# A change to a kernel

A Trainium2 kernel in Tile. Each change is traced through the code before it is run; then its result is given, and at the end why.

## The inputs

From the reference program:

~~~python
D_MODEL = 1024
BATCH = 1
SEQ = 1024
DEPTH = 2
DEC_BATCH = 1
DEC_SEQ = 64
PAST_LEN = 512
CHUNK = 64
Q_BLOCK = 128
N_EVEN = (DEPTH + 1) // 2
N_ODD = DEPTH // 2
EPS = 1e-6
SB_HEADS = 8
SB_DIM = 64
SB_WIDTH = SB_HEADS * SB_DIM
HG_HEADS = 4
HG_DK = 128
HG_DV = 128
HG_KW = HG_HEADS * HG_DK
HG_VW = HG_HEADS * HG_DV
EVEN_SPLITS = (SB_WIDTH, 2 * SB_WIDTH, 3 * SB_WIDTH, 3 * SB_WIDTH + HG_KW,
               3 * SB_WIDTH + 2 * HG_KW, 3 * SB_WIDTH + 2 * HG_KW + HG_VW)
EVEN_IN = 3 * SB_WIDTH + 2 * HG_KW + 2 * HG_VW
EVEN_OUT = SB_WIDTH + HG_VW
LRU_WIDTH = D_MODEL
LRU_BLOCKS = 8
LRU_BLK = LRU_WIDTH // LRU_BLOCKS
CONV_W = 4
C_SCALE = 8.0
D_FF = -(-8 * D_MODEL // (3 * 256)) * 256
N_MOD = 6
kernel_name = "hybrid_stickbreak_hgrn2_rglru_stream_step"
f32 = jnp.float32
~~~

The reference program's inputs, by name, type and shape:

~~~text
x_prompt: float32 [1, 1024, 1024]
x_sample: float32 [1, 64, 1024]
cache_sb_k: float32 [1, 1, 512, 8, 64]
cache_sb_v: float32 [1, 1, 512, 8, 64]
state_hgrn: float32 [1, 1, 4, 128, 128]
state_conv: float32 [1, 1, 3, 1024]
state_lru: float32 [1, 1, 1024]
c_prompt: float32 [1, 1024]
c_sample: float32 [1, 1024]
norm_mix: float32 [2, 1024]
norm_ffn: float32 [2, 1024]
w_ada: float32 [2, 1024, 6144]
b_ada: float32 [2, 6144]
w_in_even: float32 [1, 1024, 3584]
w_out_even: float32 [1, 1024, 1024]
hg_gnorm: float32 [1, 512]
hg_lb_logits: float32 [3, 512]
w_in_odd: float32 [1, 1024, 2048]
conv_w: float32 [1, 4, 1024]
conv_b: float32 [1, 1024]
lru_wa: float32 [1, 8, 128, 128]
lru_ba: float32 [1, 1024]
lru_wx: float32 [1, 8, 128, 128]
lru_bx: float32 [1, 1024]
lru_lambda: float32 [1, 1024]
w_out_odd: float32 [1, 1024, 1024]
ffn_wg: float32 [2, 1024, 2816]
ffn_wu: float32 [2, 1024, 2816]
ffn_wd: float32 [2, 2816, 1024]
final_norm: float32 [1024]
~~~

## The kernel

This version passes the check below. Parts that the changes do not touch are left out, as marked.

~~~python
from contextlib import ExitStack
import numpy as np
import concourse.bass as bass
import concourse.tile as tile
from concourse import mybir
from concourse._compat import with_exitstack
F32 = mybir.dt.float32
F32R = mybir.dt.float32r
U8 = mybir.dt.uint8
AF = mybir.ActivationFunctionType
ALU = mybir.AluOpType
P = 128
NP_ = 1024
NS = 64
NT = NP_ + NS
KD = 8
FF = 22
EPS = 1e-6
CH = [(0, 384), (384, 384), (768, 320)]
RNG = [[(0, 384, 0)], [(384, 384, 0)], [(768, 256, 0), (1024, 64, 1)]]
LEVELS = (1, 2, 4, 8, 16, 32)
SOON = 4000
V_NORM, V_LB, V_GN, V_CW, V_CB, V_BA, V_BX, V_LAM, V_BADA, V_H0, V_CV, V_END = (
    0, 40, 52, 56, 88, 96, 104, 112, 120, 216, 224, 248)
@with_exitstack
def hybrid_encoder(ctx: ExitStack, tc: tile.TileContext, I, O):
    nc = tc.nc
    V, S, G, PE = nc.vector, nc.scalar, nc.gpsimd, nc.tensor
    dma = nc.sync.dma_start
    const = ctx.enter_context(tc.tile_pool(name="const", bufs=1))
    unit = ctx.enter_context(tc.tile_pool(name="unit", bufs=8))
    wp = ctx.enter_context(tc.tile_pool(name="wp", bufs=2))
    psum = ctx.enter_context(tc.tile_pool(name="psum", bufs=2, space=bass.MemoryType.PSUM))
    dram = ctx.enter_context(tc.tile_pool(name="dram", bufs=1, space=bass.MemoryType.DRAM))
    def phase_pool(name):
        return tc.tile_pool(name=name, bufs=1, reuse_waits="tile")
    def soon():
        return tc.high_priority(offset=SOON)
    def bank(tag):
        return psum.tile([P, 512], F32, name="ps_" + tag, tag=tag, bufs={"mm": 2, "z": 2, "t": 2, "o": 2}[tag])
    def u(tag, dt=F32, name=None):
        return unit.tile([P, NT], dt, name=name or "u" + tag, tag="u" + tag)
    def split(src, hi, lo, lo_eng=None):
        S.copy(hi, src)
        (lo_eng or G).tensor_sub(lo, src, hi.bitcast(F32))
    def raw_tile():
        return wp.tile([P, 1024], F32, name="w_raw", tag="w_raw")
    def load_w(src, pool=None, tag="w"):
        pool = pool or wp
        raw = raw_tile()
        dma(raw, src)
        hi = pool.tile([P, 1024], F32R, name="w_hi", tag=tag + "_hi", bufs=2)
        lo = pool.tile([P, 1024], F32R, name="w_lo", tag=tag + "_lo", bufs=2)
        with soon():
            split(raw, hi, lo)
        return hi, lo
    def passes(w, h, k):
        hi, lo = w
        return ((hi, h[0][k]), (hi, h[1][k]), (lo, h[0][k]))
    def gemm_chunk(w, h, consume, ci, ks):
        c0, n = CH[ci]
        ps = bank("mm")
        last = 3 * len(ks) - 1
        i = 0
        for k in ks:
            for a, b in passes(w, h, k):
                PE.matmul(ps[:, :n], a[:, k * P:(k + 1) * P], b[:, c0:c0 + n], start=(i == 0), stop=(i == last))
                i += 1
        with soon():
            consume(ci, c0, n, ps[:, :n])
    def gemm(w, h, consume, ks=range(KD)):
        for ci in range(3):
            gemm_chunk(w, h, consume, ci, ks)
    def gemm_group(blocks, h):
        for ci in range(3):
            for w, consume in blocks:
                gemm_chunk(w, h, consume, ci, range(KD))
    vec = const.tile([P, V_END], F32, name="vec")
    c_sb = const.tile([P, KD, 2], F32, name="c_sb")
    ident = const.tile([P, P], F32, name="ident")
    masks = const.tile([P, 6, P], U8, name="masks")
    causal = const.tile([P, P], F32, name="causal")
    strict = const.tile([P, P], F32, name="strict")
    ones = const.tile([P, P], F32, name="ones")
    eps = const.tile([P, 1], F32, name="eps")
    sc = const.tile([P, KD, 2], F32, name="sc")
    mods = [const.tile([P, 48, 2], F32, name=f"mods{l}") for l in range(2)]
    scale = [[const.tile([P, KD, 2], F32, name=f"scale{l}{i}") for i in range(2)] for l in range(2)]
    dma(c_sb, I["cT"])
    dma(vec, I["vecs"])
    G.memset(ones, 1.0)
    G.memset(eps, EPS)
    S.activation(sc, c_sb, AF.Sigmoid)
    V.tensor_mul(sc, sc, c_sb)
    def load_consts():
        dma(ident, I["ident"])
        dma(causal, I["causal"])
        dma(strict, I["strict"])
        mraw = raw_tile()
        dma(mraw[:, :768], I["masks"])
        V.tensor_copy(masks.rearrange("p a b -> p (a b)"), mraw[:, :768])
    def mod(l, i):
        return mods[l][:, i * KD:(i + 1) * KD, :]
    def finish_mods(l, i, j0=0, j1=KD):
        m = mods[l][:, i * KD + j0:i * KD + j1, :]
        b = vec[:, V_BADA + l * 48 + i * KD + j0:V_BADA + l * 48 + i * KD + j1]
        V.tensor_add(m, m, b.unsqueeze(2).to_broadcast([P, j1 - j0, 2]))
        if i in (2, 5):
            V.tensor_scalar_add(m, m, 1.0)
        if i in (1, 4):
            w = i // 3
            g = vec[:, V_NORM + (2 * l + w) * KD + j0:V_NORM + (2 * l + w) * KD + j1]
            V.scalar_tensor_tensor(scale[l][w][:, j0:j1, :], m, 1.0, g.unsqueeze(2).to_broadcast([P, j1 - j0, 2]),
                                   ALU.add, ALU.mult)
    def mods_pe(t):
        raw = raw_tile()
        dma(raw, I["ada0"][t])
        ps = bank("o")
        for k in range(KD):
            PE.matmul(ps[:, :2], raw[:, k * P:(k + 1) * P], sc[:, k, :], start=(k == 0), stop=(k == KD - 1))
        V.tensor_copy(mods[0][:, t, :], ps[:, :2])
    def load_cbc(pool, tag, v0, k0, nk):
        t = pool.tile([P, 2, nk], F32, name="cbc", tag=tag)
        dma(t, I["cT2"][:, k0:k0 + nk].partition_broadcast(P))
        for v in range(2):
            sg = raw_tile()
            S.activation(sg[:, :nk], t[:, v, :], AF.Sigmoid)
            V.tensor_mul(t[:, v, :], t[:, v, :], sg[:, :nk])
        return t
    def mods_dve(dst, row, cb, junk, k0, nk):
        raw = raw_tile()
        dma(raw[:, :nk], I["adaT"][row][:, k0:k0 + nk])
        for v in range(2):
            V.scalar_tensor_tensor(junk(), raw[:, :nk], 1.0, cb[:, v, :], ALU.mult, ALU.mult,
                                   accum_out=dst[:, v:v + 1])
    def slots(pool, tag, bufs, n, per, width=384):
        box = []
        def get():
            i = len(box) % (n * per)
            if len(box) < n * per and i % per == 0:
                get.tiles.append(pool.tile([P, per, width], F32, name="ntmp", tag=tag, bufs=bufs))
            box.append(0)
            return get.tiles[i // per][:, i % per, :]
        get.tiles = []
        return get
    def norm_stats(ci, x, tmp):
        c0, n = CH[ci]
        accs = [tmp()[:, :n], tmp()[:, :n]]
        for k in range(KD):
            xs = x[k][:, c0:c0 + n]
            e = 1 if k in (1, 4, 7) else 0
            if k < 2:
                S.activation(accs[e], xs, AF.Square)
            else:
                sq = tmp()[:, :n]
                S.activation(sq, xs, AF.Square)
                (G if e else V).tensor_add(accs[e], accs[e], sq)
        ps = bank("o")
        for e in range(2):
            PE.matmul(ps[:, :n], ones, accs[e], start=(e == 0), stop=(e == 1))
        rs = tmp()[:, :n]
        S.activation(rs, ps[:, :n], AF.Sqrt, bias=eps, scale=1.0 / 1024)
        V.reciprocal(rs, rs)
        return rs
    def norm_apply(ci, k, x, rs, l, w, h, tmp):
        c0, n = CH[ci]
        v = tmp()[:, :n]
        V.tensor_mul(v, x[k][:, c0:c0 + n], rs)
        for r0, rn, b in RNG[ci]:
            o = r0 - c0
            V.tensor_scalar(v[:, o:o + rn], v[:, o:o + rn], scale[l][w][:, k, b:b + 1],
                            mods[l][:, (3 * w) * KD + k, b:b + 1], ALU.mult, ALU.add)
        split(v, h[0][k][:, c0:c0 + n], h[1][k][:, c0:c0 + n])
    def new_h(hi_tag, lo_tag):
        return [u(hi_tag, F32R, "h_hi") for _ in range(KD)], [u(lo_tag, F32R, "h_lo") for _ in range(KD)]
    def norm_into(l, w, hi_tag, lo_tag, x, tmp):
        box = []
        def after(ci):
            if not box:
                box.append(new_h(hi_tag, lo_tag))
            rs = norm_stats(ci, x, tmp)
            for k in range(KD):
                norm_apply(ci, k, x, rs, l, w, box[0], tmp)
        return box, after
    def project(ws, hs, x, gate, after=None):
        nk = len(ws)
        for ci, (c0, n) in enumerate(CH):
            for m in range(KD):
                ps = bank("z" if m % 2 else "t")
                i = 0
                for (whi, wlo), (hhi, hlo) in zip(ws, hs):
                    for a, b in ((whi, hhi), (whi, hlo), (wlo, hhi)):
                        PE.matmul(ps[:, :n], a[:, m * P:(m + 1) * P], b[:, c0:c0 + n],
                                  start=(i == 0), stop=(i == 3 * nk - 1))
                        i += 1
                with soon():
                    for r0, rn, b in RNG[ci]:
                        V.scalar_tensor_tensor(x[m][:, r0:r0 + rn], ps[:, r0 - c0:r0 - c0 + rn], gate[:, m, b:b + 1],
                                               x[m][:, r0:r0 + rn], ALU.mult, ALU.add)
            if after is not None:
                after(ci)
    def ffn(l, x, h, fp, after, extra=None):
        pend = []
        def down(fs, aft=None):
            ws = [load_w(I["wd"][l, f], fp, "wd") for f, _ in fs]
            project(ws, [hh for _, hh in fs], x, mod(l, 5), aft)
        def gate_up(f, wx=None):
            sg = {}
            hid = [None, None]
            def gate_c(ci, c0, n, ps):
                sg[ci] = fp.tile([P, 384], F32, name="sg", bufs=6 if f < 2 else 6)
                S.activation(sg[ci][:, :n], ps, AF.Silu)
            def up_c(ci, c0, n, ps):
                if hid[0] is None:
                    hid[:] = [fp.tile([P, NT], F32R, name="hid_hi", bufs=3), fp.tile([P, NT], F32R, name="hid_lo", bufs=3)]
                t = sg[ci][:, :n]
                V.tensor_mul(t, t, ps)
                split(t, hid[0][:, c0:c0 + n], hid[1][:, c0:c0 + n], V)
            pool, tag = (fp, "wd") if wx else (None, "w")
            wg = load_w(I["wg"][l, f], pool, tag)
            wu = load_w(I["wu"][l, f], pool, tag)
            return [(wg, gate_c), (wu, up_c)], (f, hid)
        b0, p0 = gate_up(0)
        b1, p1 = gate_up(1, True)
        gemm_group(b0 + b1, h)
        pend += [p0, p1]
        for f in range(2, FF):
            blocks, p = gate_up(f)
            for w, consume in blocks:
                gemm(w, h, consume)
            pend.append(p)
            if len(pend) == 3:
                down(pend[:2])
                pend = pend[2:]
            if extra:
                extra(f)
        down(pend, after)
    o_dram = dram.tile([KD, P, NT], F32, name="o_dram")
    wi = I["w_in_even"]
    with phase_pool("mix") as mp:
        def sm(shape, name, dt=F32):
            return mp.tile(shape, dt, name=name, tag="sm", bufs=5)
        ntmp = lambda: sm([P, 384], "ntmp")
        btmp = slots(mp, "W", 4, 3, 5)
        x = [u("A", name="x") for _ in range(KD)]
        for c0, n in CH:
            for k in range(KD):
                dma(x[k][:, c0:c0 + n], I["xT"][:, k, c0:c0 + n])
        rs = [norm_stats(ci, x, ntmp) for ci in range(3)]
        h = new_h("B", "C")
        first = [wi[4], wi[8]]
        ws = []
        banks = {}
        for k in range(KD):
# ... lines 255 to 258 left out
            for ci in range(3):
                norm_apply(ci, k, x, rs[ci], 0, 0, h, btmp)
            if k == 0:
                ws = [load_w(s_) for s_ in first]
                for bi in range(2):
                    for ci in range(3):
                        banks[bi, ci] = bank(("mm", "mm", "t", "z", "z", "t")[3 * bi + ci])
            for bi in range(2):
                for ci, (c0, n) in enumerate(CH):
                    for i, (a, b) in enumerate(passes(ws[bi], h, k)):
                        PE.matmul(banks[bi, ci][:, :n], a[:, k * P:(k + 1) * P], b[:, c0:c0 + n],
                                  start=(k == 0 and i == 0), stop=(k == KD - 1 and i == 2))
        load_consts()
        def copy_to(dst):
            def c(ci, c0, n, ps):
                S.copy(dst[:, c0:c0 + n], ps)
            return c
        def attn_in(pr):
            kf, vf, qf = (u("A", name=nm) for nm in ("kf", "vf", "qf"))
            if pr == 0:
                for bi, t in enumerate((kf, vf)):
                    for ci, (c0, n) in enumerate(CH):
                        copy_to(t)(ci, c0, n, banks[bi, ci][:, :n])
            else:
                gemm(load_w(wi[4 + pr]), h, copy_to(kf))
                gemm(load_w(wi[8 + pr]), h, copy_to(vf))
            gemm(load_w(wi[pr]), h, copy_to(qf))
            dma(O["kT"][:, pr, :], kf)
            dma(O["vT"][:, pr, :], vf)
            return kf, vf, qf
        def pcopy(dst, src):
            G.tensor_scalar(dst, src, 1.0, 0.0, ALU.mult, ALU.add)
        def attn(pr, kf, vf, qf):
            for hh in range(2):
                r = 64 * hh
                ck = sm([P, 512], "ck")
                dma(ck[r:r + 64], I["ckT"][r:r + 64, pr, :])
                cv = sm([P, 4, 64], "cv")
                dma(cv, I["cv"][:, :, pr * P + r:pr * P + r + 64])
                ks = mp.tile([P, 1600], F32R, name="ks", tag="kv", bufs=3)
                for d0, src in ((0, kf[:, :1024]), (1024, ck), (1536, kf[:, 1024:])):
                    d1 = d0 + src.shape[1]
                    pcopy(ks[r:r + 64, d0:d1], src[r:r + 64])
                    G.tensor_sub(ks[64 - r:128 - r, d0:d1], src[r:r + 64], ks[r:r + 64, d0:d1].bitcast(F32))
                vs = mp.tile([P, 13, 2, 64], F32R, name="vs", tag="kv", bufs=3)
                S.copy(vs[:, 8:12, 0, :], cv)
                V.tensor_sub(vs[:, 8:12, 1, :], cv, vs[:, 8:12, 0, :].bitcast(F32))
                for tg in range(3):
                    ps = bank("t").rearrange("p (a b) -> p a b", a=4)
                    nt = 4 if tg < 2 else 1
                    rows = P if tg < 2 else 64
                    for a in range(nt):
                        c0 = (tg * 4 + a) * P
                        PE.transpose(ps[:rows, a, :], vf[:, c0:c0 + rows], ident)
                    d0 = tg * 4 if tg < 2 else 12
                    src = ps[:rows, 0:nt, r:r + 64]
                    S.copy(vs[:rows, d0:d0 + nt, 0, :], src)
                    V.tensor_sub(vs[:rows, d0:d0 + nt, 1, :], src, vs[:rows, d0:d0 + nt, 0, :].bitcast(F32))
                for g in range(5):
                    attn_block(pr, r, g, qf, ks, vs)
        def attn_block(pr, r, g, qf, ks, vs):
            q0 = 256 * g
            nq = 256 if g < 4 else 64
            M = P if g < 4 else 64
            qs = sm([P, 2, 256], "qs", F32R)
            for rr in (r, 64 - r):
                pcopy(qs[rr:rr + 64, 0, :nq], qf[r:r + 64, q0:q0 + nq])
            for rr in (r, 64 - r):
                G.tensor_sub(qs[rr:rr + 64, 1, :nq], qf[r:r + 64, q0:q0 + nq], qs[r:r + 64, 0, :nq].bitcast(F32))
            subs = []
            for s in range(2 if g < 4 else 1):
                nk = (2 * g + s + 1) * P if g < 4 else 576
                k0 = 0 if g < 4 else 1024
                W = mp.tile([P, 2, 1024], F32, name="W", tag="W", bufs=4)
                for b0 in range(0, nk, 512):
                    bn = min(512, nk - b0)
                    z = bank("z")
                    for j in range(2):
                        PE.matmul(z[:M, :bn], qs[:, j, s * P:s * P + M], ks[:, k0 + b0:k0 + b0 + bn],
                                  start=(j == 0), stop=(j == 1))
                    S.activation(W[:M, 0, b0:b0 + bn], z[:M, :bn], AF.Sigmoid, scale=-0.125)
# ... lines 340 to 342 left out
                V.tensor_tensor_scan(om[:, d:nk][:, ::-1], om[:, d:nk][:, ::-1], causal[:M, :M][:, ::-1],
                                     1.0, ALU.mult, ALU.max)
                G.tensor_mul(be[:, d:nk], be[:, d:nk], strict[:M, :M])
                if d:
                    V.tensor_tensor_scan(om[:, 0:d][:, ::-1], om[:, 0:d][:, ::-1], om[:, 0:d][:, ::-1],
                                         om[:, d:d + 1], ALU.mult, ALU.bypass)
                V.tensor_mul(be[:, 0:nk - 1], be[:, 0:nk - 1], om[:, 1:nk])
                subs.append(be)
            po = bank("o")
            if g < 4:
                tiles = [(kt, 256 if kt <= 2 * g else 128) for kt in range(2 * g + 2)]
                for t0 in range(0, len(tiles), 2):
                    pt = bank("t")
                    off = 0
                    for kt, _ in tiles[t0:t0 + 2]:
                        for s in range(2):
                            if kt <= 2 * g + s:
                                PE.transpose(pt[:, off:off + P], subs[s][:, kt * P:(kt + 1) * P], ident)
                                off += P
                    wt = mp.tile([P, 2, 512], F32R, name="wt", tag="wt", bufs=2)
                    S.copy(wt[:, 0, :off], pt[:, :off])
                    V.tensor_sub(wt[:, 1, :off], pt[:, :off], wt[:, 0, :off].bitcast(F32))
                    off = 0
                    for kt, w_ in tiles[t0:t0 + 2]:
                        for j in range(2):
                            PE.matmul(po[:, 256 - w_:256], vs[:, kt].rearrange("p a b -> p (a b)"),
                                      wt[:, j, off:off + w_], start=(kt == 0 and j == 0),
                                      stop=(kt == 2 * g + 1 and j == 1), skip_group_check=True)
                        off += w_
            else:
                pt = bank("t")
                for kt in range(5):
                    kn = P if kt < 4 else 64
                    PE.transpose(pt[:kn, kt * 64:kt * 64 + 64], subs[0][:, kt * P:kt * P + kn], ident[:64, :64])
                wt = mp.tile([P, 2, 512], F32R, name="wt", tag="wt", bufs=2)
# ... lines 378 to 380 left out
                for kt in range(5):
                    kn = P if kt < 4 else 64
                    for j in range(2):
                        PE.matmul(po[:, :64], vs[:kn, 8 + kt].rearrange("p a b -> p (a b)"),
                                  wt[:kn, j, kt * 64:kt * 64 + 64], start=(kt == 0 and j == 0),
                                  stop=(kt == 4 and j == 1))
            ot = sm([64, 2, 256], "ot")
            with soon():
                S.copy(ot[:, 0, :nq], po[64:128, :nq])
                V.tensor_add(ot[:, 1, :nq], po[0:64, :nq], ot[:, 0, :nq])
            dma(o_dram[pr, r:r + 64, q0:q0 + nq], ot[:, 1, :nq])
        lb = const.tile([P, 4], F32, name="lb")
        olb = const.tile([P, 4], F32, name="olb")
        def hgrn_consts():
            lg = vec[:, V_LB:V_LB + 12].rearrange("p (r h) -> p r h", r=3)
            mx = sm([P, 4], "mx")
            e3 = sm([P, 3, 4], "e3")
            V.tensor_max(mx, lg[:, 0, :], lg[:, 1, :])
            V.tensor_max(mx, mx, lg[:, 2, :])
            V.tensor_sub(e3, lg, mx.unsqueeze(1).to_broadcast([P, 3, 4]))
            S.activation(e3, e3, AF.Exp)
            V.tensor_add(mx, e3[:, 0, :], e3[:, 1, :])
            V.tensor_add(mx, mx, e3[:, 2, :])
            V.reciprocal(mx, mx)
            V.tensor_mul(lb, e3[:, 0, :], mx)
            V.tensor_scalar(olb, lb, -1.0, 1.0, ALU.mult, ALU.add)
        def hgrn_in(hd):
            def un(name):
                if hd % 2 or name == "hvT":
                    return u("A", name=name)
                return mp.tile([P, NT], F32, name=name, tag="W", bufs=4)
            Q, K, F, gt, vf = (un(nm) for nm in ("hQ", "hK", "hF", "hg", "hvT"))
            def q_c(ci, c0, n, ps):
                t = ntmp()[:, :n]
                S.activation(t, ps, AF.Sigmoid)
                V.scalar_tensor_tensor(Q[:, c0:c0 + n], ps, 128.0 ** -0.5, t, ALU.mult, ALU.mult)
            def f_c(ci, c0, n, ps):
                S.activation(F[:, c0:c0 + n], ps, AF.Sigmoid)
                V.tensor_scalar(F[:, c0:c0 + n], F[:, c0:c0 + n], olb[:, hd:hd + 1], lb[:, hd:hd + 1],
                                ALU.mult, ALU.add)
                V.tensor_scalar(K[:, c0:c0 + n], F[:, c0:c0 + n], -1.0, 1.0, ALU.mult, ALU.add)
            def g_c(ci, c0, n, ps):
                S.activation(gt[:, c0:c0 + n], ps, AF.Sigmoid)
                V.tensor_mul(gt[:, c0:c0 + n], gt[:, c0:c0 + n], ps)
            gemm(load_w(wi[16 + hd]), h, f_c)
            gemm(load_w(wi[12 + hd]), h, q_c)
            gemm(load_w(wi[20 + hd]), h, copy_to(vf))
            gemm(load_w(wi[24 + hd]), h, g_c)
            return Q, K, F, gt, vf
        def hgrn(hd, Q, K, F, gt, vf):
            vt = mp.tile([P, 9, P], F32, name="vt", tag="kv", bufs=3)
            A = mp.tile([P, 9, P], F32, name="A", tag="kv", bufs=3)
            def tok_major(dst, src):
                for tg in range(3):
                    ps = bank("t").rearrange("p (a b) -> p a b", a=4)
                    nt = 4 if tg < 2 else 1
                    rows = P if tg < 2 else 64
                    for a in range(nt):
                        c0 = (tg * 4 + a) * P
                        PE.transpose(ps[:rows, a, :], src[:, c0:c0 + rows], ident)
                    S.copy(dst[:rows, tg * 4:tg * 4 + nt, :], ps[:rows, :nt, :])
            tok_major(vt, vf)
            def level(mask):
                for tg in range(3):
                    ps = bank("z").rearrange("p (a b) -> p a b", a=4)
                    nt = 4 if tg < 2 else 1
                    L = P if tg < 2 else 64
                    for a in range(nt):
                        c0 = (tg * 4 + a) * P
                        PE.matmul(ps[:L, a, :L], K[:, c0:c0 + L], Q[:, c0:c0 + L], start=True, stop=True)
                    dst = A[:L, tg * 4:tg * 4 + nt, :L]
                    src = ps[:L, :nt, :L]
                    if mask is None:
                        V.tensor_mul(dst, src, ident[:L, :L].unsqueeze(1).to_broadcast([L, nt, L]))
                    else:
                        V.copy_predicated(dst, masks[:L, mask, :L].unsqueeze(1).to_broadcast([L, nt, L]), src)
            level(None)
            V.tensor_mul(Q, Q, F)
            for li, m in enumerate(LEVELS):
                level(li)
                nb = NT // (2 * m)
                tv = F.rearrange("p (b two m) -> p b two m", two=2, m=m)[:, :, :, 0]
                qv = Q.rearrange("p (b two m) -> p b two m", two=2, m=m)
                kv = K.rearrange("p (b two m) -> p b two m", two=2, m=m)
                G.tensor_mul(kv[:, :, 0, :], kv[:, :, 0, :], tv[:, :, 1].unsqueeze(2).to_broadcast([P, nb, m]))
                V.tensor_mul(qv[:, :, 1, :], qv[:, :, 1, :], tv[:, :, 0].unsqueeze(2).to_broadcast([P, nb, m]))
                V.tensor_mul(tv[:, :, 0], tv[:, :, 0], tv[:, :, 1])
            for tg in range(2):
                ps = bank("z").rearrange("p (a b) -> p a b", a=4)
                for a in range(4):
                    c0 = (tg * 4 + a) * P
                    PE.matmul(ps[:64, a, :64], K[:, c0:c0 + 64], Q[:, c0 + 64:c0 + 128], start=True, stop=True)
                S.copy(A[:64, tg * 4:tg * 4 + 4, 64:128], ps[:64, :, :64])
            tv = F[:, :NP_].rearrange("p (b two m) -> p b two m", two=2, m=64)[:, :, :, 0]
            qv = Q[:, :NP_].rearrange("p (b two m) -> p b two m", two=2, m=64)
            kv = K[:, :NP_].rearrange("p (b two m) -> p b two m", two=2, m=64)
            G.tensor_mul(kv[:, :, 0, :], kv[:, :, 0, :], tv[:, :, 1].unsqueeze(2).to_broadcast([P, 8, 64]))
            V.tensor_mul(qv[:, :, 1, :], qv[:, :, 1, :], tv[:, :, 0].unsqueeze(2).to_broadcast([P, 8, 64]))
            V.tensor_mul(tv[:, :, 0], tv[:, :, 0], tv[:, :, 1])
            kt = mp.tile([P, 9, P], F32, name="kt", tag="wt", bufs=2)
            tok_major(kt, K)
            St = mp.tile([P, 10, P], F32, name="St", tag="wt", bufs=2)
            hs0 = St[:, 9, :]
            dma(hs0, I["s0"][:, hd, :])
            for n in range(8):
                ps = bank("t")
                PE.matmul(ps[:, :P], kt[:, n, :], vt[:, n, :], start=True, stop=True)
                if n == 0:
                    V.tensor_copy(St[:, 0, :], ps[:, :P])
# ... lines 490 to 497 left out
            for tg in range(3):
                po = bank("z")
                nt = 4 if tg < 2 else 1
                L = P if tg < 2 else 64
                for a in range(nt):
                    n = tg * 4 + a
                    c0 = n * P
                    po_n = po[:, a * P:a * P + L]
                    PE.matmul(po_n, vt[:L, n, :], A[:L, n, :L], start=True, stop=(n == 0))
                    if n > 0:
                        PE.matmul(po_n, St[:, n - 1, :] if n < 8 else hs0, Q[:, c0:c0 + L],
                                  start=False, stop=True)
                w_ = nt * L
                c0 = tg * 512
                sq = sm([P, 512], "hsq")[:, :w_]
                S.activation(sq, po[:, :w_], AF.Square)
                pn = bank("o")
                PE.matmul(pn[:, :w_], ones, sq, start=True, stop=True)
                S.activation(sq, pn[:, :w_], AF.Sqrt, bias=eps, scale=1.0 / 128)
                V.reciprocal(sq, sq)
                V.tensor_mul(sq, sq, po[:, :w_])
                V.scalar_tensor_tensor(sq, sq, vec[:, V_GN + hd:V_GN + hd + 1], gt[:, c0:c0 + w_], ALU.mult, ALU.mult)
                dma(o_dram[4 + hd, :, c0:c0 + w_], sq)
        half = const.tile([P, 24, 2, 2], F32, name="half")
        def ada_half(k, rows):
            cb = load_cbc(mp, "cb", 0, 512 * k, 512) if rows[0] == 0 else ada_half.cb
            ada_half.cb = cb
            for r_ in rows:
                mods_dve(half[:, r_, k], r_, cb, lambda: sm([P, 512], "junk", mybir.dt.bfloat16), 512 * k, 512)
        a_in = attn_in(0)
        for pr in range(4):
            attn(pr, *a_in)
            if pr < 3:
                a_in = attn_in(pr + 1)
            else:
                hgrn_consts()
                h_in = hgrn_in(0)
        for hd in range(4):
            hgrn(hd, *h_in)
            if hd < 3:
                h_in = hgrn_in(hd + 1)
            ada_half(hd // 2, range(12 * (hd % 2), 12 * (hd % 2) + 12))
        V.tensor_add(mods[0][:, 16:40, :], half[:, :, 0, :], half[:, :, 1, :])
        for i in (2, 3, 4):
            finish_mods(0, i)
        x = [u("B", name="x") for _ in range(KD)]
        for k in range(KD):
            dma(x[k], I["xT"][:, k, :])
        box, after = norm_into(0, 1, "A", "C", x, slots(mp, "W", 4, 3, 5))
        for g in range(4):
            hs, ws = [], []
            for j in range(2):
                kt = 2 * g + j
                if g < 2:
                    hi, lo = u("C", F32R, "o_hi"), u("C", F32R, "o_lo")
                else:
                    tag, nb = (("W", 4), ("W", 4), ("kv", 3), ("wt", 2))[kt - 4]
                    hi, lo = (mp.tile([P, NT], F32R, name=nm, tag=tag, bufs=nb) for nm in ("o_hi", "o_lo"))
                for c0, n in ((0, 512), (512, 512), (1024, 64)):
                    raw = sm([P, 512], "o_raw")[:, :n]
                    dma(raw, o_dram[kt, :, c0:c0 + n])
                    split(raw, hi[:, c0:c0 + n], lo[:, c0:c0 + n], V)
                hs.append((hi, lo))
                ws.append(load_w(I["w_out_even"][kt]))
            project(ws, hs, x, mod(0, 2), after if g == 3 else None)
    with phase_pool("ffn0") as fp:
        ntmp = lambda: fp.tile([P, 384], F32, name="ntmp", bufs=10)
        cb = load_cbc(fp, "cb", 0, 0, 1024)
        todo = [(0, 5, j) for j in range(KD)] + [(1, i, j) for i in range(6) for j in range(KD)]
        def ada_some(n):
            for _ in range(min(n, len(todo))):
                l, i, j = todo.pop(0)
                t = i * KD + j
                mods_dve(mods[l][:, t, :], l * 48 + t - 16, cb,
                         lambda: fp.tile([P, 1024], mybir.dt.bfloat16, name="junk", bufs=1), 0, 1024)
                if j == KD - 1:
                    finish_mods(l, i)
        ada_some(8)
        box2, after = norm_into(1, 0, "A", "C", x, ntmp)
        ffn(0, x, box[0], fp, after, lambda f: ada_some(3))
    h = box2[0]
    with phase_pool("odd") as gp:
        un = lambda name, dt=F32, w=NT: gp.tile([P, w], dt, name=name, tag="un", bufs=8)
        lam = vec[:, V_LAM:V_LAM + 8]
        ls, ls2, t1, t2, t3 = (gp.tile([P, 8], F32, name=nm) for nm in ("ls", "ls2", "t1", "t2", "t3"))
# ... lines 583 to 594 left out
        V.tensor_scalar_min(t1, lam, 0.0)
        V.scalar_tensor_tensor(t1, t3, -2.0, t1, ALU.mult, ALU.add)
        V.tensor_scalar_mul(ls, t1, 8.0)
        V.tensor_scalar_mul(ls2, t1, -8.0)
        convp = gp.tile([P, KD, 3], F32, name="convp")
        convs = gp.tile([P, KD, 3], F32, name="convs")
        lrup = gp.tile([P, KD], F32, name="lrup")
        lrus = gp.tile([P, KD], F32, name="lrus")
        wio = I["w_in_odd"]
        OS = 1027
        def odd_in(j, wx=False):
            t = {}
            def g_c(ci, c0, n, ps):
                if "ge" not in t:
                    t["ge"] = un("ge")
                S.activation(t["ge"][:, c0:c0 + n], ps, AF.Gelu_apprx_tanh)
            def x_c(ci, c0, n, ps):
                if "xp" not in t:
                    t["xp"] = un("xp", F32, 1096)
                m = min(n, NP_ - c0)
                S.copy(t["xp"][:, 3 + c0:3 + c0 + m], ps[:, :m])
                if m < n:
                    S.copy(t["xp"][:, OS + 3:OS + 67], ps[:, m:n])
            pool, tag = (gp, "wx") if wx else (None, "w")
            return [(load_w(wio[8 + j], pool, tag), x_c), (load_w(wio[j], pool, tag), g_c)], t
        def odd_mid(j, t):
# ... lines 621 to 635 left out
            gw = gp.tile([P, 2, P], F32, name="gw", bufs=1)
            dma(gw[:, 0, :], I["lru_wa"][:, j, :])
            dma(gw[:, 1, :], I["lru_wx"][:, j, :])
            gwh = gp.tile([P, 2, P], F32R, name="gwh", bufs=2)
            gwl = gp.tile([P, 2, P], F32R, name="gwl", bufs=2)
# ... lines 641 to 645 left out
                def r_c(ci, c0, n, ps):
                    S.activation(tg[:, c0:c0 + n], ps, AF.Sigmoid, bias=bias)
# ... lines 648 to 665 left out
            hi = gp.tile([P, NT], F32R, name="o_hi", bufs=2)
            lo = gp.tile([P, NT], F32R, name="o_lo", bufs=2)
            split(ge, hi, lo)
            return hi, lo
        box, after = norm_into(1, 1, "A", "C", x, slots(gp, "un", 8, 6, 2))
# ... lines 671 to 690 left out
    with phase_pool("ffn1") as fp:
        ntmp = lambda: fp.tile([P, 384], F32, name="ntmp", bufs=10)
        def final(ci):
            c0, n = CH[ci]
            rs = norm_stats(ci, x, ntmp)
            for k in range(KD):
                y = ntmp()[:, :n]
                V.scalar_tensor_tensor(y, x[k][:, c0:c0 + n], vec[:, V_NORM + 32 + k:V_NORM + 33 + k], rs,
                                       ALU.mult, ALU.mult)
                dma(O["yT"][:, k, c0:c0 + n], y)
# ... lines 701 to 728 left out
    vs = [np.concatenate([feat(g["norm_mix"][0]), feat(g["norm_ffn"][0]), feat(g["norm_mix"][1]),
                          feat(g["norm_ffn"][1]), feat(g["final_norm"])], axis=1),
          feat(g["hg_lb_logits"]).reshape(P, 12), feat(g["hg_gnorm"][0]),
          t(feat(g["conv_w"][0]).transpose(0, 2, 1)).reshape(P, 32), feat(g["conv_b"][0]),
          feat(g["lru_ba"][0]), feat(g["lru_bx"][0]), feat(g["lru_lambda"][0]),
          feat(g["b_ada"]).reshape(P, 96), feat(g["state_lru"][0, 0]),
# ... lines 735 to 743 left out
_OUT = {"yT": (P, KD, NT), "kT": (P, 4, NT), "vT": (P, 4, NT), "Sp": (P, 4, P), "Ss": (P, 4, P),
        "convp": (P, KD, 3), "convs": (P, KD, 3), "lrup": (P, KD), "lrus": (P, KD)}
def kernel(**inputs):
# ... lines 747 to 750 left out
    ins = {k: nc.dram_tensor(f"in_{k}", a.shape, mybir.dt.from_np(a.dtype), kind="ExternalInput").ap()
           for k, a in d.items()}
    outs = {k: nc.dram_tensor(f"out_{k}", s, F32, kind="ExternalOutput").ap() for k, s in _OUT.items()}
# ... lines 754 to 768 left out
~~~

## The check

Each version is built for the chip and then run in the instruction-level simulator with its race detector on. The run must end, and the outputs must be finite and agree with the reference within bounds. A version can fail by a data race, a semaphore race, a deadlock, NaN or inf, wrong values, a read of memory that it has not written, or a refusal by the build. The simulator fills memory that was never written with NaN and refuses most reads of bytes that still belong to an earlier tile. Tile gives a tile its slot at its first write; tiles of one tag take their slots in the order in which the code first writes them, while other ready work may be reordered; a deadlock over slots is found when the kernel is built. The race detector takes semaphore waits and drains, with what follows from them, as order. Queue order serves between TensorE's matmuls and transposes, except in the row-tile case below; on another engine it does not order a compute instruction's write after an earlier compute instruction's read, whatever the distance. It also counts as data races, when nothing orders them, two engines on one PSUM bank and 32-partition quadrant, reads included; two matmuls from different row tiles of one tiling mode into one bank and quadrant; and two Pool instructions in which different Q7 cores both read or both write the same 16 partitions, the cores being counted from each operand's start partition. A wait on an engine's compute instruction covers its earlier compute instructions. Most reads of SBUF or PSUM bytes last written under another tensor's name are refused, padding included.

## Change 1, to the kernel above

~~~diff
--- before.py
+++ after.py
@@ -20,6 +20,7 @@
 RNG = [[(0, 384, 0)], [(384, 384, 0)], [(768, 256, 0), (1024, 64, 1)]]
 LEVELS = (1, 2, 4, 8, 16, 32)
 SOON = 4000
+LATE = 4000
 V_NORM, V_LB, V_GN, V_CW, V_CB, V_BA, V_BX, V_LAM, V_BADA, V_H0, V_CV, V_END = (
     0, 40, 52, 56, 88, 96, 104, 112, 120, 216, 224, 248)
 @with_exitstack
@@ -36,6 +37,8 @@
         return tc.tile_pool(name=name, bufs=1, reuse_waits="tile")
     def soon():
         return tc.high_priority(offset=SOON)
+    def later():
+        return tc.high_priority(offset=-LATE)
     def bank(tag):
         return psum.tile([P, 512], F32, name="ps_" + tag, tag=tag, bufs={"mm": 2, "z": 2, "t": 2, "o": 2}[tag])
     def u(tag, dt=F32, name=None):
@@ -57,6 +60,7 @@
     def passes(w, h, k):
         hi, lo = w
         return ((hi, h[0][k]), (hi, h[1][k]), (lo, h[0][k]))
+    tick = []
     def gemm_chunk(w, h, consume, ci, ks):
         c0, n = CH[ci]
         ps = bank("mm")
@@ -68,6 +72,8 @@
                 i += 1
         with soon():
             consume(ci, c0, n, ps[:, :n])
+        if tick:
+            tick[0]()
     def gemm(w, h, consume, ks=range(KD)):
         for ci in range(3):
             gemm_chunk(w, h, consume, ci, ks)
@@ -143,7 +149,7 @@
             return get.tiles[i // per][:, i % per, :]
         get.tiles = []
         return get
-    def norm_stats(ci, x, tmp):
+    def norm_stats(ci, x, tmp, keep=None):
         c0, n = CH[ci]
         accs = [tmp()[:, :n], tmp()[:, :n]]
         for k in range(KD):
@@ -158,7 +164,7 @@
         ps = bank("o")
         for e in range(2):
             PE.matmul(ps[:, :n], ones, accs[e], start=(e == 0), stop=(e == 1))
-        rs = tmp()[:, :n]
+        rs = (keep or tmp)()[:, :n]
         S.activation(rs, ps[:, :n], AF.Sqrt, bias=eps, scale=1.0 / 1024)
         V.reciprocal(rs, rs)
         return rs
@@ -199,7 +205,7 @@
                                                x[m][:, r0:r0 + rn], ALU.mult, ALU.add)
             if after is not None:
                 after(ci)
-    def ffn(l, x, h, fp, after, extra=None):
+    def ffn(l, x, h, fp, after):
         pend = []
         def down(fs, aft=None):
             ws = [load_w(I["wd"][l, f], fp, "wd") for f, _ in fs]
@@ -232,21 +238,19 @@
             if len(pend) == 3:
                 down(pend[:2])
                 pend = pend[2:]
-            if extra:
-                extra(f)
         down(pend, after)
     o_dram = dram.tile([KD, P, NT], F32, name="o_dram")
     wi = I["w_in_even"]
     with phase_pool("mix") as mp:
         def sm(shape, name, dt=F32):
-            return mp.tile(shape, dt, name=name, tag="sm", bufs=5)
+            return mp.tile(shape, dt, name=name, tag="sm", bufs=3)
         ntmp = lambda: sm([P, 384], "ntmp")
         btmp = slots(mp, "W", 4, 3, 5)
         x = [u("A", name="x") for _ in range(KD)]
         for c0, n in CH:
             for k in range(KD):
                 dma(x[k][:, c0:c0 + n], I["xT"][:, k, c0:c0 + n])
-        rs = [norm_stats(ci, x, ntmp) for ci in range(3)]
+        rs = [norm_stats(ci, x, btmp, ntmp) for ci in range(3)]
         h = new_h("B", "C")
         first = [wi[4], wi[8]]
         ws = []
@@ -286,43 +290,39 @@
             dma(O["kT"][:, pr, :], kf)
             dma(O["vT"][:, pr, :], vf)
             return kf, vf, qf
-        def pcopy(dst, src):
-            G.tensor_scalar(dst, src, 1.0, 0.0, ALU.mult, ALU.add)
-        def attn(pr, kf, vf, qf):
-            for hh in range(2):
-                r = 64 * hh
-                ck = sm([P, 512], "ck")
-                dma(ck[r:r + 64], I["ckT"][r:r + 64, pr, :])
-                cv = sm([P, 4, 64], "cv")
-                dma(cv, I["cv"][:, :, pr * P + r:pr * P + r + 64])
-                ks = mp.tile([P, 1600], F32R, name="ks", tag="kv", bufs=3)
-                for d0, src in ((0, kf[:, :1024]), (1024, ck), (1536, kf[:, 1024:])):
-                    d1 = d0 + src.shape[1]
-                    pcopy(ks[r:r + 64, d0:d1], src[r:r + 64])
-                    G.tensor_sub(ks[64 - r:128 - r, d0:d1], src[r:r + 64], ks[r:r + 64, d0:d1].bitcast(F32))
-                vs = mp.tile([P, 13, 2, 64], F32R, name="vs", tag="kv", bufs=3)
-                S.copy(vs[:, 8:12, 0, :], cv)
-                V.tensor_sub(vs[:, 8:12, 1, :], cv, vs[:, 8:12, 0, :].bitcast(F32))
-                for tg in range(3):
-                    ps = bank("t").rearrange("p (a b) -> p a b", a=4)
-                    nt = 4 if tg < 2 else 1
-                    rows = P if tg < 2 else 64
-                    for a in range(nt):
-                        c0 = (tg * 4 + a) * P
-                        PE.transpose(ps[:rows, a, :], vf[:, c0:c0 + rows], ident)
-                    d0 = tg * 4 if tg < 2 else 12
-                    src = ps[:rows, 0:nt, r:r + 64]
-                    S.copy(vs[:rows, d0:d0 + nt, 0, :], src)
-                    V.tensor_sub(vs[:rows, d0:d0 + nt, 1, :], src, vs[:rows, d0:d0 + nt, 0, :].bitcast(F32))
-                for g in range(5):
-                    attn_block(pr, r, g, qf, ks, vs)
-        def attn_block(pr, r, g, qf, ks, vs):
+        def attn_prep(pr, hh, kf, vf, qf):
+            r = 64 * hh
+            ck = sm([P, 512], "ck")
+            dma(ck[r:r + 64], I["ckT"][r:r + 64, pr, :])
+            cv = sm([P, 4, 64], "cv")
+            dma(cv, I["cv"][:, :, pr * P + r:pr * P + r + 64])
+            ks = mp.tile([P, 1600], F32R, name="ks", tag="kv", bufs=3)
+            for d0, src in ((0, kf[:, :1024]), (1024, ck), (1536, kf[:, 1024:])):
+                d1 = d0 + src.shape[1]
+                S.copy(ks[r:r + 64, d0:d1], src[r:r + 64])
+                G.tensor_sub(ks[64 - r:128 - r, d0:d1], src[r:r + 64], ks[r:r + 64, d0:d1].bitcast(F32))
+            vs = mp.tile([P, 13, 2, 64], F32R, name="vs", tag="kv", bufs=3)
+            S.copy(vs[:, 8:12, 0, :], cv)
+            G.tensor_sub(vs[:, 8:12, 1, :], cv, vs[:, 8:12, 0, :].bitcast(F32))
+            for tg in range(3):
+                ps = bank("t").rearrange("p (a b) -> p a b", a=4)
+                nt = 4 if tg < 2 else 1
+                rows = P if tg < 2 else 64
+                for a in range(nt):
+                    c0 = (tg * 4 + a) * P
+                    PE.transpose(ps[:rows, a, :], vf[:, c0:c0 + rows], ident)
+                d0 = tg * 4 if tg < 2 else 12
+                src = ps[:rows, 0:nt, r:r + 64]
+                S.copy(vs[:rows, d0:d0 + nt, 0, :], src)
+                V.tensor_sub(vs[:rows, d0:d0 + nt, 1, :], src, vs[:rows, d0:d0 + nt, 0, :].bitcast(F32))
+            return ks, vs
+        def attn_w(r, g, qf, ks):
             q0 = 256 * g
             nq = 256 if g < 4 else 64
             M = P if g < 4 else 64
-            qs = sm([P, 2, 256], "qs", F32R)
+            qs = mp.tile([P, 2, 256], F32R, name="qs", tag="qs", bufs=3)
             for rr in (r, 64 - r):
-                pcopy(qs[rr:rr + 64, 0, :nq], qf[r:r + 64, q0:q0 + nq])
+                S.copy(qs[rr:rr + 64, 0, :nq], qf[r:r + 64, q0:q0 + nq])
             for rr in (r, 64 - r):
                 G.tensor_sub(qs[rr:rr + 64, 1, :nq], qf[r:r + 64, q0:q0 + nq], qs[r:r + 64, 0, :nq].bitcast(F32))
             subs = []
@@ -348,6 +348,10 @@
                                          om[:, d:d + 1], ALU.mult, ALU.bypass)
                 V.tensor_mul(be[:, 0:nk - 1], be[:, 0:nk - 1], om[:, 1:nk])
                 subs.append(be)
+            return subs
+        def attn_o(pr, r, g, subs, vs):
+            q0 = 256 * g
+            nq = 256 if g < 4 else 64
             po = bank("o")
             if g < 4:
                 tiles = [(kt, 256 if kt <= 2 * g else 128) for kt in range(2 * g + 2)]
@@ -406,7 +410,7 @@
             V.tensor_scalar(olb, lb, -1.0, 1.0, ALU.mult, ALU.add)
         def hgrn_in(hd):
             def un(name):
-                if hd % 2 or name == "hvT":
+                if hd % 2 == 0 or name == "hvT":
                     return u("A", name=name)
                 return mp.tile([P, NT], F32, name=name, tag="W", bufs=4)
             Q, K, F, gt, vf = (un(nm) for nm in ("hQ", "hK", "hF", "hg", "hvT"))
@@ -441,23 +445,27 @@
                     S.copy(dst[:rows, tg * 4:tg * 4 + nt, :], ps[:rows, :nt, :])
             tok_major(vt, vf)
             def level(mask):
+                out = []
                 for tg in range(3):
-                    ps = bank("z").rearrange("p (a b) -> p a b", a=4)
+                    ps = bank("z" if tg % 2 == 0 else "t").rearrange("p (a b) -> p a b", a=4)
                     nt = 4 if tg < 2 else 1
                     L = P if tg < 2 else 64
                     for a in range(nt):
                         c0 = (tg * 4 + a) * P
                         PE.matmul(ps[:L, a, :L], K[:, c0:c0 + L], Q[:, c0:c0 + L], start=True, stop=True)
-                    dst = A[:L, tg * 4:tg * 4 + nt, :L]
-                    src = ps[:L, :nt, :L]
+                    out.append((A[:L, tg * 4:tg * 4 + nt, :L], ps[:L, :nt, :L], L, nt))
+                return mask, out
+            def merge(mask, out):
+                for dst, src, L, nt in out:
                     if mask is None:
                         V.tensor_mul(dst, src, ident[:L, :L].unsqueeze(1).to_broadcast([L, nt, L]))
                     else:
                         V.copy_predicated(dst, masks[:L, mask, :L].unsqueeze(1).to_broadcast([L, nt, L]), src)
-            level(None)
+            lv = level(None)
             V.tensor_mul(Q, Q, F)
+            merge(*lv)
             for li, m in enumerate(LEVELS):
-                level(li)
+                lv = level(li)
                 nb = NT // (2 * m)
                 tv = F.rearrange("p (b two m) -> p b two m", two=2, m=m)[:, :, :, 0]
                 qv = Q.rearrange("p (b two m) -> p b two m", two=2, m=m)
@@ -465,6 +473,7 @@
                 G.tensor_mul(kv[:, :, 0, :], kv[:, :, 0, :], tv[:, :, 1].unsqueeze(2).to_broadcast([P, nb, m]))
                 V.tensor_mul(qv[:, :, 1, :], qv[:, :, 1, :], tv[:, :, 0].unsqueeze(2).to_broadcast([P, nb, m]))
                 V.tensor_mul(tv[:, :, 0], tv[:, :, 0], tv[:, :, 1])
+                merge(*lv)
             for tg in range(2):
                 ps = bank("z").rearrange("p (a b) -> p a b", a=4)
                 for a in range(4):
@@ -518,41 +527,58 @@
                 V.tensor_mul(sq, sq, po[:, :w_])
                 V.scalar_tensor_tensor(sq, sq, vec[:, V_GN + hd:V_GN + hd + 1], gt[:, c0:c0 + w_], ALU.mult, ALU.mult)
                 dma(o_dram[4 + hd, :, c0:c0 + w_], sq)
-        half = const.tile([P, 24, 2, 2], F32, name="half")
-        def ada_half(k, rows):
-            cb = load_cbc(mp, "cb", 0, 512 * k, 512) if rows[0] == 0 else ada_half.cb
-            ada_half.cb = cb
-            for r_ in rows:
-                mods_dve(half[:, r_, k], r_, cb, lambda: sm([P, 512], "junk", mybir.dt.bfloat16), 512 * k, 512)
-        a_in = attn_in(0)
-        for pr in range(4):
-            attn(pr, *a_in)
-            if pr < 3:
-                a_in = attn_in(pr + 1)
-            else:
-                hgrn_consts()
-                h_in = hgrn_in(0)
+        part = const.tile([P, 24, 2], F32, name="part")
+        def ada_part(k):
+            cb = load_cbc(mp, "cb", 0, 256 * k, 256)
+            dst = part if k else mods[0][:, 16:40, :]
+            for r_ in range(24):
+                mods_dve(dst[:, r_, :], r_, cb, lambda: sm([P, 256], "junk", mybir.dt.bfloat16), 256 * k, 256)
+            if k:
+                V.tensor_add(mods[0][:, 16:40, :], mods[0][:, 16:40, :], part)
+        ins = {0: attn_in(0)}
+        pend = None
+        prep = attn_prep(0, 0, *ins[0])
+        for hd in range(8):
+            pr, hh = divmod(hd, 2)
+            ks, vs = prep
+            for g in range(5):
+                subs = attn_w(64 * hh, g, ins[pr][2], ks)
+                if pend:
+                    attn_o(*pend)
+                pend = (pr, 64 * hh, g, subs, vs)
+                if g == 0 and hh == 0:
+                    with later():
+                        if pr < 3:
+                            ins[pr + 1] = attn_in(pr + 1)
+                        else:
+                            hgrn_consts()
+                            h_in = hgrn_in(0)
+                if g == 2 and hd < 7:
+                    prep = attn_prep((hd + 1) // 2, 1 - hh, *ins[(hd + 1) // 2])
+        attn_o(*pend)
         for hd in range(4):
+            nxt = None
+            if hd < 3:
+                with later():
+                    nxt = hgrn_in(hd + 1)
+            with later():
+                ada_part(hd)
             hgrn(hd, *h_in)
-            if hd < 3:
-                h_in = hgrn_in(hd + 1)
-            ada_half(hd // 2, range(12 * (hd % 2), 12 * (hd % 2) + 12))
-        V.tensor_add(mods[0][:, 16:40, :], half[:, :, 0, :], half[:, :, 1, :])
+            h_in = nxt
         for i in (2, 3, 4):
             finish_mods(0, i)
         x = [u("B", name="x") for _ in range(KD)]
         for k in range(KD):
             dma(x[k], I["xT"][:, k, :])
-        box, after = norm_into(0, 1, "A", "C", x, slots(mp, "W", 4, 3, 5))
+        box, after = norm_into(0, 1, "A", "C", x, slots(mp, "kv", 3, 3, 4))
         for g in range(4):
             hs, ws = [], []
             for j in range(2):
                 kt = 2 * g + j
-                if g < 2:
-                    hi, lo = u("C", F32R, "o_hi"), u("C", F32R, "o_lo")
+                if g < 3:
+                    hi, lo = (u("C" if g < 2 else "A", F32R, nm) for nm in ("o_hi", "o_lo"))
                 else:
-                    tag, nb = (("W", 4), ("W", 4), ("kv", 3), ("wt", 2))[kt - 4]
-                    hi, lo = (mp.tile([P, NT], F32R, name=nm, tag=tag, bufs=nb) for nm in ("o_hi", "o_lo"))
+                    hi, lo = (mp.tile([P, NT], F32R, name=nm, tag="W", bufs=4) for nm in ("o_hi", "o_lo"))
                 for c0, n in ((0, 512), (512, 512), (1024, 64)):
                     raw = sm([P, 512], "o_raw")[:, :n]
                     dma(raw, o_dram[kt, :, c0:c0 + n])
@@ -574,7 +600,15 @@
                     finish_mods(l, i)
         ada_some(8)
         box2, after = norm_into(1, 0, "A", "C", x, ntmp)
-        ffn(0, x, box[0], fp, after, lambda f: ada_some(3))
+        cnt = [0]
+        def ada_tick():
+            cnt[0] += 1
+            if cnt[0] > 12 and cnt[0] % 2 == 0:
+                with later():
+                    ada_some(1)
+        tick.append(ada_tick)
+        ffn(0, x, box[0], fp, after)
+        tick.clear()
     h = box2[0]
     with phase_pool("odd") as gp:
         un = lambda name, dt=F32, w=NT: gp.tile([P, w], dt, name=name, tag="un", bufs=8)
~~~

### Trace

**Step 1. The diff, in order.**
- `LATE` and `later()`: a negative priority offset.
- `tick`, called at the end of `gemm_chunk`.
- `norm_stats` gains `keep`, which supplies the `rs` tile.
- `ffn` loses `extra`.
- Tag `sm` goes from 5 to 3 bufs; the first norm takes its temps from `btmp` (tag `W`) and `rs` from `sm`.
- `attn` is split into `attn_prep`, `attn_w` and `attn_o`; Pool copies become `S.copy`; `qs` gets its own tag (3 bufs); the `cv` low half moves from V to G.
- `hgrn_in`: even heads use `uA`, odd heads `W`.
- `level` returns its banks (z, t, z), and `merge` reads them later.
- `ada_half` becomes `ada_part`, four K-slices of 256; `half` becomes `part`.
- The driver is software pipelined.
- The second norm uses `slots(mp, "kv", 3, 3, 4)`; the `o_hi`/`o_lo` tiles of g=2 use `A`, those of g=3 use `W`.
- `ada_tick` is used in ffn0.

**Step 2. Space in `mix`.** `qs` adds 3 × 2048 = 6144 B. `sm` drops 2 × 2048 = 4096 B. `cb` falls from 2·512·4 = 4096 to 2·256·4 = 2048 B. The sum is 0, and `part` (192 B) replaces `half` (384 B). The new `kv` temps are 4·384·4 = 6144 B, below `vs` at 6656 B. The total does not grow.

**Step 3. First norm.** Each `norm_stats` takes 2 accs and 6 `sq` from 15 `btmp` pieces, so an acc is not overwritten within its chunk. Three `rs` fill exactly three `sm` slots until the last `norm_apply`. The next printed `sm` request is `ck` in `attn_prep`, after that loop. Lines 255 to 258 are left out; no verdict rests on them.

**Step 4. Do `kv` slots and `t` banks close a cycle?** At hd=0, g=2, `attn_prep` asks for ks1 and vs1 while ks0 and vs0 live: four tiles, three slots. vs1 needs ks0 released, and ks0 is last read by `attn_w(4)`. Meanwhile prep's transposes hold both `t` banks until they are copied into vs1, and `attn_o(2)`, which frees the W tiles of g=2, wants `t` after prep. W then holds g=2 (2) and g=3 (2), so the W tile of g=4 waits for `attn_o(2)`. That looks like a cycle.

**Step 5. The exact last read of ks0.** It is the matmul `PE.matmul(z[:M, :bn], qs..., ks...)`, which writes `z` and not W. For g=4, nk = 576, so there are two `z` tiles (512 and 64), exactly the two `z` bufs. The g=3 `z` tiles drain into W tiles freed by `attn_o(1)`, which is written before prep. The g=4 `qs` takes the slot of g=1. The g=4 matmuls therefore run without a W tile, ks0 is released, vs1 is written, `t` is freed and `attn_o(2)` goes on. The step 4 suspicion falls, with no spare `z` bank.

**Step 6. Middle and last heads.** At hd=1 the pending `attn_o` of head 0, g=4 runs at g=0, freeing vs0 before ks2 needs it. Heads 2 to 6 repeat this; at hd=7 `hd < 7` stops the prep. `prep` indexes `ins[(hd + 1) // 2]`: for hd=1 that is `ins[1]`, made at hd=0. The final `attn_o(*pend)` covers head 7, g=4.

**Step 7. `uA` and `sm` during projections.** `attn_in(pr+1)` makes 3+3 = 6 of 8. At hd=6 `hgrn_in(0)` takes five beside the three of pair 3: exactly 8, the tiles of pair 2 having had their last reads in head 5. The `sm` order is mx, e3, three `q_c` temps, then `ot`; none of the former needs that `ot`. `hgrn_in(1)` takes W×4 and one A, total A 6. `hgrn_in(2)` needs A slots of `hgrn(0)`, and `hgrn_in(3)` needs W slots of `hgrn(1)`, both written earlier.

**Step 8. Operand legality.** `S.copy(qs[rr:rr + 64, 0, :nq], qf[r:r + 64,...])` moves between partition halves; starts are 0 or 64 and both are SBUF. `G.tensor_sub(vs[:, 8:12, 1, :], cv, ...)` has no PSUM operand; the PSUM subtraction stays on V. F32R outputs by `S.copy` are as in `split`.

**Step 9. Pool cores.** The two `qs` subtractions read the same `qf[r:r+64]` and `qs[r:r+64, 0]`, with equal starts, hence equal cores, and write disjoint halves. For `ks`, r=0 and r=64 read disjoint partitions of `kf`. The new 128-partition write to `vs` may land in a slot where `ks` was written by 64-partition Pool operations. PE matmuls waited on those, and the first write `S.copy(vs[:, 8:12, 0, :], cv)` waits on those matmuls, so order follows.

**Step 10. `level` and `merge`.** The matmuls read K and Q before the updates are written, so values equal the old ones; the banks are z, t, z, three live within 2+2. The next `level` follows `merge`. The A tile is first written by `merge(*lv)` of the identity level, covering the same area as before. Only V reads these banks, after PE's completion under Tile's bank tracking.

**Step 11. `ada_part`.** For k=0 the 24 rows go to `mods[0][:, 16:40, :]`; k=1, 2, 3 write `part` and add it. The slices 0, 256, 512 and 768 cover 1024. The sum is complete before `finish_mods(0, i)`. The junk tiles precede `hsq` in `sm`, and their writes on V read only `w_raw` and `cb`.

**Step 12. Second norm.** There are 12 pieces. Chunk 0: accs 0–1, sq 2–7, rs 8, v 9, 10, 11, 0–4; `rs` survives. Chunk 1: accs 5–6, sq 7–11 and 0, rs 1, v 2–9; also sound. The `kv` tiles are free after `hgrn(3)`. The g=2 group holds four `A` slots until its `project`, before `new_h("A", "C")` at g=3. W holds exactly four tiles at g=3.

**Step 13. `ada_tick`.** The group gives 12 chunks, then 20 × 6 = 120. Even counts above 12 give 60 calls; 48 items remain after `ada_some(8)`, so they end at count 108. `mods[1]` is complete before the last `down(pend, after)`. The junk slot waits on V alone.

**Step 14. Unseen parts.** Lines 378 to 380 now sit in `attn_o`, where `M` is not defined; whether they use it is not visible. The second `ffn` call is also left out, as is the builder's handling of a negative offset. The Trainium skill does not say anything on these.

**Step 15. Forecast.** No printed line gives a race, stale read or wrong value. The riskiest new access is the first write of vs(hd+1) in `kv`; it is closed by the g=4 matmuls writing only two free `z` banks. A deadlock is the residual risk, since several resources are filled exactly. A pass is forecast.

Verdict before the run: it passes the check (chance of passing: 71 in 100).

### Result

The version passed the check.

## Why change 1 passed

A near version deadlocked:

~~~text
DeadlockException: Deadlock detected!
Tile ntmp_158 (needed by I-159, InstActivation from kernel.py::162) is waiting for a slot of tag 'sm' of pool 'mix' (bufs=3); all of that tag's slots are held by ntmp_151, ntmp_154, ntmp_155.
Tile w_raw_267 (needed by I-268, InstDMACopy from kernel.py::54) is waiting for a slot of tag 'w_raw' (without tag= or offset=, a tile's tag is its name) of pool 'wp' (bufs=2); all of that tag's slots are held by w_raw_226, w_raw_238.
Tile cbc_5731 (needed by I-5732, InstDMACopy from kernel.py::130) is waiting for a slot of tag 'cb' of pool 'mix' (bufs=1); all of that tag's slots are held by cbc_4973.
[cut]
~~~

From that version to this one:

~~~diff
--- before.py
+++ after.py
@@ -150,5 +150,5 @@
         get.tiles = []
         return get
-    def norm_stats(ci, x, tmp):
+    def norm_stats(ci, x, tmp, keep=None):
         c0, n = CH[ci]
         accs = [tmp()[:, :n], tmp()[:, :n]]
@@ -165,5 +165,5 @@
         for e in range(2):
             PE.matmul(ps[:, :n], ones, accs[e], start=(e == 0), stop=(e == 1))
-        rs = tmp()[:, :n]
+        rs = (keep or tmp)()[:, :n]
         S.activation(rs, ps[:, :n], AF.Sqrt, bias=eps, scale=1.0 / 1024)
         V.reciprocal(rs, rs)
@@ -251,5 +251,5 @@
             for k in range(KD):
                 dma(x[k][:, c0:c0 + n], I["xT"][:, k, c0:c0 + n])
-        rs = [norm_stats(ci, x, ntmp) for ci in range(3)]
+        rs = [norm_stats(ci, x, btmp, ntmp) for ci in range(3)]
         h = new_h("B", "C")
         first = [wi[4], wi[8]]
~~~

The easiest place to break is the opening norm, because `sm` shrinks to `bufs=3`. All three `rs` tiles stay live until the `norm_apply` loop, which follows every `norm_stats` call. In the near version, `norm_stats(ci, x, ntmp)` draws the accumulators and squares from `sm` as well. Chunk 0 fits: two accumulators and one rotating `sq`, then `rs` in a freed slot. In chunk 1 that `rs` and two accumulators fill three slots, and the first `sq` has none. The accumulators are released only by the `ones` matmuls, which need the later additions, so the wait is circular.

The message names this: `ntmp_158`, needed by I-159, an InstActivation, waits on `sm`, held by `ntmp_151`, `ntmp_154` and `ntmp_155`. These are likely the first `rs` and the second chunk's accumulators. The waits for `w_raw` and `cb` are likely consequences.

Here `norm_stats(ci, x, btmp, ntmp)` with `(keep or tmp)()` leaves only the three `rs` in `sm`. Each chunk draws eight of the fifteen `W` pieces, so no accumulator is reused within its chunk. The deciding rule, that a first write waits for a slot of its tag, comes from the checker's slot rule and the message; the counts come from the code. The build finds this deadlock, so no program reaches a chip.

The trace in hindsight. The forecast was right. Step 3 decided it against the near version's fault: two accumulators and six squares go to fifteen `btmp` pieces, and "Three `rs` fill exactly three `sm` slots". It did not spell out that the same draws from `sm` would lock in chunk 1.

Recounted: step 2's sum of 0, step 12's piece order, and step 13's 60 calls with the 48 remaining items ending at count 108 all hold. Step 5 properly withdraws step 4's cycle.

Step 14 rested on left-out lines; the pass settles that an undefined `M` and the negative offset do not stop this build. Step 15's residual deadlock doubt is settled too.

To carry over. When a change cuts the bufs of a shared tag, count for each later chunk the results kept from earlier chunks plus the accumulators and one temporary. If that exceeds the slots, give the tag more bufs, or the kept results and the temporaries separate tags, as here, or use each chunk's result before the next chunk's statistics, as `norm_into` does.
